# A change to a kernel

A Trainium2 kernel in raw Bass. Each change is traced through the code before it is run; then its result is given, and at the end why.

## The inputs

From the reference program:

~~~python
D_MODEL = 1024
BATCH = 1
SEQ = 512
DEPTH = 1
CHUNK = 64
HEAD_DIM = 64
RWKV_HEADS = 8
D_RWKV = RWKV_HEADS * HEAD_DIM
DECAY_LORA = 64
ICLR_LORA = 64
DECAY_SCALE = 0.606531
GN_EPS = 64e-5
ATT_HEADS = 8
D_ATT = ATT_HEADS * HEAD_DIM
IDX_HEADS = 8
IDX_DIM = 64
TOPK_MAX = 256
Q_BLOCK = 128
NORM_EPS = 1e-6
N_RWKV_COLS = 3 * D_RWKV + DECAY_LORA + ICLR_LORA + D_RWKV
N_DSA_COLS = 3 * D_ATT + D_ATT + IDX_HEADS * IDX_DIM + IDX_DIM + IDX_HEADS
N_MERGE_COLS = 2 * D_MODEL
N_IN = N_RWKV_COLS + N_DSA_COLS + N_MERGE_COLS
RWKV_SPLITS = (D_RWKV, 2 * D_RWKV, 3 * D_RWKV, 3 * D_RWKV + DECAY_LORA,
               3 * D_RWKV + DECAY_LORA + ICLR_LORA)
DSA_SPLITS = (D_ATT, 2 * D_ATT, 3 * D_ATT, 4 * D_ATT,
              4 * D_ATT + IDX_HEADS * IDX_DIM,
              4 * D_ATT + IDX_HEADS * IDX_DIM + IDX_DIM)
_first_inputs = first_inputs
_narrow_inputs = first_inputs
GRID_W = 64
CTX_LEN = 256
D_MIX = D_MODEL
CONV_CH = D_MIX // 2
CONV_WIDTH = 31
def setup_inputs(seed=0):
    out = dict(first_inputs(seed))
    for name, value in second_inputs(seed + 1).items():
        if name != "x":
            out[name + "_2"] = value
    for name, value in third_inputs(seed + 2).items():
        if name != "x":
            out[name + "_3"] = value
    return out
def setup_inputs(seed=0):
    import zlib
    import numpy as np
    out = dict(_drawn_inputs(seed))
    spreads = {}
    factors = {'q_gain': 5.89,
     'k_gain': 7.6,
     'b_mod_2': 2.92,
     'norm_mix_g_2': 8.0,
     'conv_b_2': 7.84,
     'conv_ln_g_2': 8.0,
     'conv_ln_b_2': 8.0,
     'rpb_2': 8.0,
     'norm_ffn_g_2': 6.184}
    for name, (base, spread) in spreads.items():
        noise = np.random.default_rng([zlib.crc32(name.encode()), seed]).standard_normal(out[name].shape)
        drawn = base * np.exp(spread * noise) if base else spread * noise
        out[name] = jnp.asarray(drawn.astype(out[name].dtype))
    for name, factor in factors.items():
        out[name] = (out[name] * factor).astype(out[name].dtype)
    return out
~~~

## The kernel

This version passes the check below. Parts that the changes do not touch are left out, as marked.

~~~python
from contextlib import ExitStack, nullcontext
import numpy as np
import concourse.bass as bass
from concourse import mybir
F32 = mybir.dt.float32
ALU = mybir.AluOpType
ACT = mybir.ActivationFunctionType
AXX = mybir.AxisListType.X
MUL, ADD, SUB, MAX, MIN = ALU.mult, ALU.add, ALU.subtract, ALU.max, ALU.min
P = 128
T = 512
D = 1024
KD = D // P
TB = T // P
L = 256
HD = 64
BIG = 1e30
BANKS = 8
RING = 4
# ... lines 20 to 31 left out
        self.sem, self.total, self.base = sem, 0, 0
# ... lines 33 to 35 left out
    def at(self, n):
        return self.base + n
# ... lines 38 to 40 left out
    def __call__(self, ins, sig=None, step=1):
# ... lines 42 to 46 left out
    def after(self, sig, n):
        self.eng.wait_ge(sig.sem, sig.at(n))
# ... lines 49 to 71 left out
    first = np.clip(query - 8, 0, 48)
# ... lines 73 to 90 left out
class Chip:
# ... lines 92 to 108 left out
        self.ps = ctx.enter_context(nc.psum_tensor("ps", [P, BANKS, 512], F32))
        self.S = {}
# ... lines 111 to 117 left out
        first = len(block1_plan(arrays) + block2_mixer_plan(arrays))
# ... lines 119 to 134 left out
    def meet(self, eng):
        for sem, n in self.ends:
# ... lines 137 to 140 left out
    def counter(self, name):
        if name not in self.S:
            self.S[name] = Counter(self.ctx.enter_context(self.nc.semaphore(name)))
# ... lines 144 to 146 left out
    def v(self, name, i=0, n=None):
        a, w = AT[name]
        return self.vec[:, a + i:a + i + (n or 1)]
# ... lines 150 to 157 left out
    def slot(self, i, n=1, kt=None):
# ... lines 159 to 165 left out
    def stream(self, sp, upto):
        upto = min(upto, len(self.plan))
        while self.issued < upto:
# ... lines 169 to 172 left out
            sources, kt, c = self.plan[i]
# ... lines 174 to 177 left out
            dst = self.block_view(i)
            for src, c0, n in sources:
                if len(src.shape) == 2:
                    dst = self.slots[self.slot_of[i]][:, 0:kt * c]
                    sp.dma_start(dst, src).then_inc(sig.sem, 16)
                elif src.shape[1] < kt:
                    sp.dma_start(dst[:, c0:c0 + src.shape[1], 0:n], src).then_inc(sig.sem, 16)
                else:
                    sp.dma_start(dst[:, :, c0:c0 + n], src).then_inc(sig.sem, 16)
# ... lines 187 to 192 left out
    def weight_parts(self, i):
        w = self.block_view(i)
# ... lines 195 to 202 left out
    def block_view(self, i):
        _, kt, c = self.plan[i]
        return self.slots[self.slot_of[i]][:, 0:kt * c].rearrange("p (k c) -> p k c", k=kt)
    def block_wait(self, eng, i):
        eng.wait_ge(*self.arrived[i])
def blocks(w, c0, c1):
    kt = w.shape[0] // P
    width = min(SLOT // kt, 512)
    out = []
    for c in range(c0, c1, width):
        n = min(width, c1 - c)
        out.append(([(w[:, c:c + n].rearrange("(k p) c -> p k c", p=P), 0, n)], kt, n))
    return out
def joined(w, parts):
# ... lines 217 to 221 left out
def nothing(*engine):
# ... lines 223 to 231 left out
def weight_sums(ch, i):
    return seq(*[weight_sum(ch, i, n) for n in range(4)])
def activation_sum(ch, n, source=None):
# ... lines 235 to 239 left out
def activation_sums(ch, source=None):
    return seq(*[activation_sum(ch, n, source) for n in range(4)])
PRODUCTS = (1, 6, 7, 5, 3, 4, 2)
PLAIN_FIRST = (1, 2, 6, 7, 5, 3, 4)
def seven_tiles(ch, tiles, b, natural, dst, before=None, plain_first=False):
# ... lines 245 to 247 left out
    def first(a, act, ps, sig):
        if before:
            before(a)
        a(act.copy(d11, ps.rearrange("p (m t) -> p m t", m=2)), None if plain_first else sig)
        if plain_first:
            a(act.copy(d12, ps.rearrange("p (m t) -> p m t", m=2)), sig)
    def add(*steps, after_copy=False):
        def part(v, dve, ps, sig):
            if after_copy:
                v.after(by_act, copied)
            for out, x, op in steps:
                got = ps.rearrange("p (m t) -> p m t", m=2)
                v(dve.tensor_tensor(out, x, got, op), sig if out is steps[-1][0] else None)
        return part
# ... lines 262 to 268 left out
def seven_into_stream(ch, tiles, b, n, source, room, gains=None):
# ... lines 270 to 274 left out
    def first(a, act, ps, sig):
        a(act.copy(u, taken(ps)), sig)
# ... lines 277 to 300 left out
STREAM_DONE = [2, 3, 0, 1, 6, 7, 4, 5]
def norm_beside_seven(norm, beside, summed=True):
# ... lines 303 to 309 left out
    beside.add(5, scalar=squares(6, norm.square(0), norm.square(1)), vector=None)
    beside.add(6, scalar=squares(7, norm.square(2), norm.square(3)), vector=norm.gather(1))
    beside.add(7, vector=seq(norm.gather(2), norm.gather(3)))
    beside.add(12, scalar=squares(13, norm.square(4), norm.square(5), norm.square_quarter(0)))
    beside.add(12, vector=seq(norm.gather(4), norm.gather(5)))
# ... lines 315 to 324 left out
def project(ch, nblocks, tiles, ahead=None, extra_sync=None, vector_first=None, vector_after=None, scalar_after=None,
            banks=BANKS, tensor_beside={}, vector_beside={}, scalar_beside={}, norm=None, normed_from=0, order=None, split=None,
            joined=None, early=None):
    nc = ch.nc
    first = ch.used
    R = banks
    order = order or list(range(R))
    if ahead is None:
        ahead = RING3 if first >= ch.third_block else RING
# ... lines 334 to 337 left out
    def shape(t):
        b, kind, where, src, ntok, _ = t
        c = ch.plan[first + b][2] if b is not None else P
        if kind == "T":
            return min(P, c - where), ntok
        if kind == "N":
            return P, c
        if isinstance(kind, tuple):
            return P, T if kind[0] == "W" else kind[2] - kind[1]
# ... lines 347 to 350 left out
    meet = nothing if joined else ch.meet
    with nullcontext(ch.block) as block:
        @block.sync
        def _(sp):
            meet(sp)
            if extra_sync:
                extra_sync(sp)
            ch.stream(sp, first + nblocks + ahead)
        @block.tensor
        def _(pe):
            last = -1
            if joined:
                pe.wait_ge(by_act.sem, by_act.at(0))
                pe.wait_ge(by_dve.sem, by_dve.at(0))
            meet(pe)
            tensor_beside.get(-1, nothing)(pe)
            if split:
                count, half_ready, between = split
                ch.block_wait(pe, first)
                half_ready(pe)
                for n in range(count):
                    _, _, where, src, ntok, _ = tiles[n]
                    for k in range(2):
                        pe.matmul(ch.ps[:, order[n], 0:ntok], ch.block_view(first)[:, k, where:where + P], src[:, k, 0:ntok],
                                  start=k == 0, stop=False)
                    between.get(n, nothing)(pe)
# ... lines 377 to 388 stand in the diff
                i = first + b if b is not None else None
                if b is not None and b != last:
                    ch.block_wait(pe, i)
                    last = b
                if n >= R:
                    if tiles[n - R][5][1] is not None:
                        pe.wait_ge(by_dve.sem, by_dve.at(int(nv[n - R])))
                    else:
                        pe.wait_ge(by_act.sem, by_act.at(int(na[n - R])))
                m, f = shape(t)
                bank = ch.ps[:, order[n % R], :]
                if kind == "X":
                    pe.wait_ge(by_act.sem, by_act.at(int(na[where])))
                    ins = pe.transpose(bank[:, 0:P], src, ch.m("ident"))
                    ins.then_inc(ready.sem, 1)
                    ready.total += 1
                    tensor_beside.get(n, nothing)(pe)
                    continue
                w = ch.block_view(i)
                _, kt, c = ch.plan[i]
                if kind[0] == "W":
                    a_, b_, need_w, need_h = product_operands(ch, i, kind[1], src)
                    if need_w:
                        pe.wait_ge(weight_ready.sem, 4 * ch.sum_order[i] + need_w)
                    if (norm or src is not None) and need_h:
                        pe.wait_ge(h_ready.sem, h_ready.at(need_h))
                    for j in range(2):
                        if j == 1 and n - 0.5 in tensor_beside:
                            tensor_beside[n - 0.5](pe)
                        for k in range(4):
                            if n == normed_from and j == 0 and norm:
                                norm.wait(pe, k)
                            if n == normed_from + 1 and j == 0 and norm and kind[1] == 2:
                                norm.wait(pe, 4 + k)
                            cols = slice(j * P, (j + 1) * P)
                            st, mv = (b_[:, k, cols], a_[:, k, :]) if kind[2] else (a_[:, k, cols], b_[:, k, :])
                            ins = pe.matmul(bank[:, j * L:(j + 1) * L], st, mv, start=k == 0, stop=k == 3)
                elif kind == "M":
                    for k in range(kt):
                        for g in range(4):
# ... lines 429 to 435 stand in the diff
                            norm.wait(pe, k)
                        if k and n - 1 + k / kt in tensor_beside:
                            tensor_beside[n - 1 + k / kt](pe)
                        if kind == "T":
                            ins = pe.matmul(bank[0:m, 0:f], w[:, k, where:where + m], src[:, k, 0:ntok],
                                            start=k == 0, stop=k == kt - 1)
                        else:
                            c0 = kind[1] if isinstance(kind, tuple) else 0
                            ins = pe.matmul(bank[0:m, 0:f], src[:, k, where:where + P], w[:, k, c0:c0 + f],
                                            start=k == 0, stop=k == kt - 1)
                ins.then_inc(ready.sem, 1)
                ready.total += 1
                tensor_beside.get(n, nothing)(pe)
        @block.scalar
        def _(act):
            a = Line(act, ch.S["scalar_step"])
            if joined and ch.vector_end:
                act.wait_ge(*ch.vector_end)
            meet(act)
# ... lines 455 to 458 left out
            scalar_beside.get(-1, nothing)(a, act)
            for n, t in enumerate(tiles):
                if t[5][0] is not None:
                    m, f = shape(t)
                    a.after(ready, n + 1)
                    t[5][0](a, act, ch.ps[0:m, order[n % R], 0:f], by_act)
                scalar_beside.get(n, nothing)(a, act)
# ... lines 466 to 469 left out
        def _(dve):
            v = Line(dve, ch.S["vector_step"])
            if joined and ch.scalar_before:
                dve.wait_ge(*ch.scalar_before)
            meet(dve)
# ... lines 475 to 478 left out
            vector_beside.get(-1, nothing)(v, dve)
            for n, t in enumerate(tiles):
                if t[5][1] is not None:
# ... lines 482 to 485 left out
                    t[5][1](v, dve, ch.ps[0:m, order[n % R], 0:f], by_dve)
                vector_beside.get(n, nothing)(v, dve)
# ... lines 488 to 490 left out
    ch.used = first + nblocks
# ... lines 492 to 497 left out
    dst, bias, first = band
# ... lines 499 to 503 left out
def modulated(ch, tiles, nblocks, bands):
# ... lines 505 to 508 left out
    for kind, i in sorted(place, key=place.get):
        b = place[kind, i]
        if kind == "main":
# ... lines 512 to 524 left out
    dst, bias, first = band
# ... lines 526 to 531 left out
def copy_to(out):
    return (lambda a, act, ps, sig: a(act.copy(out, ps), sig), None)
def act_to(out, func, **kw):
    return (lambda a, act, ps, sig: a(act.activation(out, ps, func, **kw), sig), None)
def inverse_root(a, act, out, src, scale, eps, done):
    a(act.activation(out, src, ACT.Ln, bias=eps, scale=scale))
# ... lines 538 to 542 left out
class Norm:
    def __init__(self, ch, src, dst, ntok, gain, shift, bank, sq, room, tag="", order=None, banded=False):
        self.order, self.banded = order or list(range(src.shape[1])), banded
        self.ch, self.src, self.dst, self.n, self.gain, self.bias = ch, src, dst, ntok, gain, shift
        self.kt, self.bank = src.shape[1], ch.ps[:, bank, 0:ntok]
        self.sq, self.rstd, self.tmp = sq[:, :, 0:ntok], room[:, 0, 0:ntok], room[:, 1:3, 0:ntok]
# ... lines 549 to 552 left out
    def square(self, k):
        def part(a, act):
            if k >= 4:
                a.after(self.gathered, k - 3)
            a(act.square(self.room(k), self.src[:, self.order[k], :]), self.squares)
# ... lines 558 to 563 left out
    def sum(self, pe):
        pe.wait_ge(self.gathered.sem, self.gathered.at(self.kt - 2))
        pe.matmul(self.bank, self.ch.m("ones"), self.room(0), start=True, stop=False)
        pe.wait_ge(self.squares.sem, self.squares.at(self.kt))
        pe.matmul(self.bank, self.ch.m("ones"), self.room(self.kt - 1), start=False, stop=True).then_inc(self.sums.sem, 1)
        self.sums.total += 1
    def square_quarter(self, i):
        n, cols = self.order[6], slice(i * L, (i + 1) * L)
        def part(a, act):
            a(act.square(self.tmp[:, i, :].rearrange("p (m t) -> p m t", m=2), self.src[:, n:n + 2, cols]), self.squares)
# ... lines 574 to 590 left out
    def root(self, a, act):
        a.after(self.sums, 1)
        inverse_root(a, act, self.rstd, self.bank, 1.0 / (P * self.kt), self.ch.eps[:, 0:1], self.rooted)
    def add_shift(self, a, act):
        for k in range(self.kt if self.bias is not None else 0):
# ... lines 596 to 600 left out
    def scale(self, v, dve):
        v.after(self.rooted, 1)
        for k in range(self.kt):
# ... lines 604 to 606 left out
            v(dve.scalar_tensor_tensor(out, self.src[:, k, :], self.gain[k], self.rstd, MUL, MUL), self.scaled)
# ... lines 608 to 610 left out
class ChainedNorm:
    def __init__(self, ch, gain, gain2, sq, order):
        self.ch, self.order, self.kt, self.sq = ch, order, KD, sq
        self.src, self.dst, self.g, self.g2 = ch.xT, ch.hT, gain, gain2
        self.sum_bank, self.turn_bank, self.both_rooms, self.first_room = (ch.ps[:, i, :] for i in (0, 1, 6, 7))
        self.columns, self.both = ch.sm[:, 0:16].rearrange("p (k c) -> p k c", c=2), ch.sm[:, 16:24]
        self.r1, self.t, self.r2, self.half = (ch.sm[:, 168 + 4 * i:172 + 4 * i] for i in range(4))
        self.rows = sq[0:2, 0, :]
# ... lines 619 to 628 left out
    def square(self, k):
        def part(a, act):
            if k >= 4:
                a.after(self.sums, k - 3)
            a(act.square(self.sq[:, k % 4, :], self.src[:, self.order[k], :]), self.squares)
        return part
    def sum(self, k):
        def part(pe):
# ... lines 637 to 639 left out
            pe.matmul(self.sum_bank[0:2, :], self.columns[:, self.order[k], :], self.sq[:, k % 4, :], start=k == 0,
# ... lines 641 to 643 left out
    def copy_sums(self, a, act):
        a.after(self.sums, KD)
        a(act.copy(self.rows, self.sum_bank[0:2, :]), self.copied)
# ... lines 647 to 699 left out
def seq(*parts):
    def run(*engine):
        for part in parts:
            part(*engine)
    return run
class Beside:
    def __init__(self):
        self.tensor, self.scalar, self.vector = {}, {}, {}
    def add(self, where, tensor=None, scalar=None, vector=None):
        place = int(np.floor(where))
        for parts, key, part in ((self.tensor, where, tensor), (self.scalar, place, scalar),
                                 (self.vector, place, vector)):
            if part:
                parts[key] = seq(parts[key], part) if key in parts else part
    def project(self, ch, nblocks, tiles, **options):
        project(ch, nblocks, tiles, tensor_beside=self.tensor, scalar_beside=self.scalar,
                vector_beside=self.vector, **options)
def beside_stream(norm, n0=0):
# ... lines 718 to 723 left out
    kt = norm.kt
# ... lines 725 to 730 left out
def block1_start(ch, block):
    nc, A, ps = ch.nc, ch.A, ch.ps
    got_vec, got_masks, got_rest = ch.counters("vectors_loaded", "masks_loaded", "other_masks_loaded")
    got_x = ch.counters(*[f"x_loaded{i}" for i in range(4)])
    zeroed, conditions, squares, gathered, sums, rooted, rows, staged, turned, ready = ch.counters(
        "conditions_zeroed", "conditions_ready", "norm_squares", "norm_gathered", "norm_sums", "norm_root", "ada_rows",
        "rows_staged", "rows_turned", "h_ready")
# ... lines 738 to 740 left out
        ch.free_at[b] = (rows.sem, rows.at(n + 1))
    @block.sync
    def _(sp):
        def load(dst, src, got):
            sp.dma_start(dst, src).then_inc(got.sem, 16)
# ... lines 746 to 753 left out
    def modulation(pe, n):
        w = ch.block_view(ada[n])
# ... lines 756 to 767 left out
    def _(pe):
# ... lines 769 to 788 left out
    def _(act):
# ... lines 790 to 801 left out
        for n in range(4):
            a.after(rows, n + 1)
            a(act.copy(ch.mstage[:, n, :], ps[:, 4 + n % 2, 0:P]), staged)
    @block.vector
    def _(dve):
# ... lines 807 to 818 left out
        for n, first in enumerate(ADA_ORDER):
# ... lines 820 to 834 left out
def block1_rwkv_projection(ch):
# ... lines 836 to 838 left out
    for dst, first, b in outs:
# ... lines 840 to 858 left out
    at = [woven.index(t) for group in groups for t in group]
    beside = Beside()
    load = rwkv_prepare(ch, beside, at[1:5], at[5:9], at[13:17])
    with nullcontext(ch.block) as block:
        early = block1_start(ch, block)
        beside.project(ch, 16, woven, banks=4, ahead=1, extra_sync=load, joined=block, early=early)
def rwkv_prepare(ch, beside, k_at, r_at, g_at):
    ps = ch.ps
# ... lines 867 to 869 left out
    before, cum, inverse = ch.slot(8), ch.slot(5), ch.slot(10)
    aux = ch.counter("aux_loaded")
    (sq_ready, th_ready, products, lora_out, roots, cum_ready, exps, cml_ready, bonus_in) = ch.counters(
# ... lines 873 to 875 left out
    def load(sp):
        for dst, src in ((wup[0:64, :], ch.A["w_up"]), (wup[64:128, :], ch.A["a_up"])):
            sp.dma_start(dst, src).then_inc(aux.sem, 16)
            aux.total += 16
    def product(pe, *args):
        pe.matmul(*args, start=True, stop=True).then_inc(products.sem, 1)
        products.total += 1
# ... lines 883 to 907 left out
    def sigmoids(first):
        def part(a, act):
            for j in (first, first + 1):
                for i, (out, bias) in enumerate(((before, "w0"), (key, "a0"))):
                    a.after(products, 2 * j + i + 1)
# ... lines 913 to 915 left out
    def key_roots(a, act):
        for j in range(4):
            a.after(products, 9 + j)
# ... lines 919 to 937 left out
    def keys(v, dve):
# ... lines 939 to 956 left out
    def bonus(v, dve):
        for j in range(4):
            v.after(products, 13 + j)
# ... lines 960 to 965 left out
    beside.add(r_at[1], None, None, keys)
# ... lines 967 to 969 left out
    return load
def rwkv_within_chunks(ch):
    nc, ps = ch.nc, ch.ps
    nT, bT = ch.slot(4), ch.slot(6)
    vN, nN = ch.slot(11), ch.rslot(7)
    w1T, w2 = ch.slot(0), ch.slot(1)
    order = [0, 2, 1, 3, 4, 6, 5, 7]
    place = {h: q for q, h in enumerate(order)}
    room = ch.ring.rearrange("p r n -> p (r n)").rearrange("p (i n) -> p i n", n=2048)
# ... lines 979 to 984 stand in the diff
    def group(i, g):
        return room[:, i, g * 512:(g + 1) * 512].rearrange("p (n t) -> p n t", t=64)
    def keys(h, c):
        return slice(64 * (h % 2), 64 * (h % 2) + 64), h // 2, slice(c * 64, (c + 1) * 64)
    def wide(mask):
        return mask.unsqueeze(1).to_broadcast([P, 8, 64])
    plain = [("copy", D2, XD, D_), ("copy", XD2, D_, XD), ("copy", D_, XD2, D2), ("both", None, D2, None),
             ("add", INV, D_, INV), ("copy", D2, XD, D_), ("add", INV, D2, INV), ("copy", XD2, INV, "I"),
             ("copy", D2, XO, XD2), ("add", D_, D2, INV), ("add", D_, D2, D_), ("add", D_, D2, D_),
             ("copy", XD, LK, D_), ("w2", None, XD, "v")]
    with nullcontext(ch.block) as block:
        @block.tensor
        def _(pe):
            n = 0
            ch.meet(pe)
            rows_left = iter(range(16))
            def turn_rows():
# ... lines 1002 to 1006 left out
                for j in range(4):
                    ins = pe.transpose(ps[:, R + i % 2, j * P:(j + 1) * P],
# ... lines 1009 to 1011 left out
            def free(unit):
                if unit >= R:
                    pe.wait_ge(evacuated.sem, evacuated.at(unit - R + 1))
            def ready(ins):
                ins.then_inc(products.sem, 1)
                products.total += 1
            for q in (0, 1, 4, 5):
                free(n + 1)
                for s in range(4):
                    for par in range(2):
                        for e in range(2):
                            rows, j, tok = keys(order[q + 2 * e], 2 * s + par)
                            ins = pe.matmul(ps[64 * par:64 * par + 64, (n + e) % R, s * P:(s + 1) * P], nT[rows, j, tok],
                                            ch.W[rows, 6:8, j * 512 + tok.start:j * 512 + tok.stop], start=True, stop=True)
                            if s == 3 and par == 1:
# ... lines 1027 to 1029 left out
            for g in (0, 2):
                free(n + 1)
                for jj in range(2):
                    for s in range(4):
                        for par in range(2):
                            for e in range(2):
                                rows, j, tok = keys(order[2 * (g + e) + jj], 2 * s + par)
                                ins = pe.matmul(ps[64 * par:64 * par + 64, (n + e) % R,
                                                   (4 * jj + s) * 64:(4 * jj + s + 1) * 64],
                                                bT[rows, j, tok], nT[rows, j, tok], start=True, stop=True)
                                if jj == 1 and s == 3 and par == 1:
# ... lines 1041 to 1045 left out
            for how, _, left, right in plain:
                if how == "w2":
                    pe.wait_ge(copied.sem, copied.at(8))
                for unit in range(8 if how == "both" else 4):
                    g = unit // 2 if how == "both" else unit
                    pe.wait_ge(evacuated.sem, evacuated.at(before[g]))
                    free(n)
                    bank = n % R
                    for q in (unit,) if how == "both" else (2 * unit, 2 * unit + 1):
                        h = order[q]
                        for s in range(4):
                            for par in range(2):
                                rows = slice(64 * par, 64 * par + 64)
# ... lines 1059 to 1061 left out
                                else:
                                    k = 4 * (q % 2) + s
                                    cols = slice(k * 64, (k + 1) * 64)
                                    moving = (ch.half_mask("I")[rows] if right == "I" else
                                              vN[rows, s, h * HD:(h + 1) * HD] if right == "v" else mat(right, par, q, s))
                                ins = pe.matmul(ps[rows, bank, cols], mat(left, par, q, s), moving, start=True, stop=True)
# ... lines 1068 to 1070 left out
                    if unit == 0:
                        turn_rows()
                before = list(after)
            for jp in range(2):
                free(n + 1)
                for jj in range(2):
                    for s in range(4):
                        for e in range(2):
                            for par in range(2):
                                odd = (e + par) % 2
                                h = 2 * (2 * jp + jj) + odd
                                ins = pe.matmul(ps[64 * odd:64 * odd + 64, (n + par) % R,
                                                   (4 * jj + s) * 64:(4 * jj + s + 1) * 64],
                                                nN[64 * par:64 * par + 64, s, h * HD:(h + 1) * HD],
                                                mat(D_, par, place[h], s), start=True, stop=True)
# ... lines 1086 to 1091 stand in the diff
            ch.meet(act)
# ... lines 1093 to 1098 stand in the diff
            v = Line(dve, ch.S["vector_step"])
            n = 0
            ch.meet(dve)
            for q in (0, 2, 1, 3, 4, 6, 5, 7):
                v.after(products, n + 1)
                both = room[:, D_:LK + 1:LK, q * 256:(q + 1) * 256].rearrange("p i (s t) -> p s i t", t=64)
                mask = ch.half_mask("L16", 2).rearrange("p (i t) -> p i t", t=64)
                v(dve.tensor_tensor(both, ps[:, n % R, :].rearrange("p (s i t) -> p s i t", i=2, t=64),
                                    mask.unsqueeze(1).to_broadcast([P, 4, 2, 64]), MUL), evacuated)
                n += 1
            for g in range(4):
                v.after(products, n + 1)
                bank = ps[:, n % R, :].rearrange("p (n t) -> p n t", t=64)
                v(dve.tensor_tensor(group(XD, g), bank, wide(ch.half_mask("U16")), MUL))
                v(dve.tensor_tensor(group(XO, g), bank, wide(ch.half_mask("Uoff")), MUL))
                v(dve.tensor_tensor(group(INV, g), group(XD, g), wide(ch.half_mask("I")), ADD), evacuated)
                n += 1
            for how, out, _, _ in plain:
                for unit in range(8 if how == "both" else 4):
                    v.after(products, n + 1)
                    bank = ps[:, n % R, :].rearrange("p (n t) -> p n t", t=64)
                    if how == "both":
                        pair = ps[:, n % R, :].rearrange("p (s i t) -> p i s t", i=2, t=64)
                        inv, xd = (room[:, i, unit * 256:(unit + 1) * 256].rearrange("p (s t) -> p s t", t=64)
                                   for i in (INV, XD))
                        v(dve.tensor_tensor(inv, pair[:, 1], inv, ADD))
                        v(dve.tensor_copy(xd, pair[:, 0]), evacuated)
                    elif how == "copy":
                        v(dve.tensor_copy(group(out, unit), bank), evacuated)
                    elif how == "add":
                        v(dve.tensor_tensor(group(out, unit), bank, group(INV, unit), ADD), evacuated)
                    else:
                        h = order[2 * unit]
# ... lines 1132 to 1143 stand in the diff
    w1T, u = ch.slot(0), ch.slot(1)
    bN, kN, vN = ch.slot(9), ch.slot(10), ch.slot(11)
    states = [ch.rpiece(c)[:, 0:256].rearrange("p (j v) -> p j v", v=HD) for c in range(8)]
    tmp = ch.rpiece(8)[:, 0:256].rearrange("p (j v) -> p j v", v=HD)
    end = ch.sm[:, 64:96].rearrange("p (j c) -> p j c", c=8)
    u_sum, u_ready, s_sum, s_ready = ch.counters("u_sum", "u_ready", "state_sum", "state_ready")
    v_keys = ch.slot(4)
    def key_values(c):
        def part(pe):
            s, rows = c // 2, slice(64 * (c % 2), 64 * (c % 2) + 64)
            if c >= 2:
                pe.wait_ge(s_ready.sem, s_ready.at(c))
            for j in range(4):
                for e in range(2):
                    cols = slice((2 * j + e) * HD, (2 * j + e + 1) * HD)
                    pe.matmul(ps[64 * e:64 * e + 64, 6 + c % 2, j * HD:(j + 1) * HD], kN[rows, s, cols], vN[rows, s, cols],
                              start=j == 0, stop=False, skip_group_check=True)
        return part
    def read_state(c):
        def part(pe):
            rows = slice(64 * (c % 2), 64 * (c % 2) + 64)
            pe.wait_ge(s_ready.sem, s_ready.at(c + 1))
# ... lines 1166 to 1172 stand in the diff
    def write_state(c):
        def part(pe):
            s, rows = c // 2, slice(64 * (c % 2), 64 * (c % 2) + 64)
            if c > 0:
                pe.wait_ge(u_ready.sem, u_ready.at(c))
            for j in range(4):
                for e in range(2):
                    cols = slice((2 * j + e) * HD, (2 * j + e + 1) * HD)
                    ins = pe.matmul(ps[64 * e:64 * e + 64, 6 + c % 2, j * HD:(j + 1) * HD], bN[rows, s, cols],
                                    u[rows, s, cols], start=False, stop=j == 3, skip_group_check=True)
            ins.then_inc(s_sum.sem, 1)
            s_sum.total += 1
        return part
    def update(v, dve):
        v(dve.memset(states[0], 0.0), s_ready)
        for c in range(8):
# ... lines 1189 to 1195 stand in the diff
                v.after(s_sum, c + 1)
                got = ps[:, 6 + c % 2, 0:256].rearrange("p (j v) -> p j v", v=HD)
# ... lines 1198 to 1211 stand in the diff
    u, vN, yT = ch.slot(1), ch.slot(11), ch.slot(2)
    states = [ch.rpiece(c)[:, 0:256].rearrange("p (j v) -> p j v", v=HD) for c in range(8)]
    mb = [ch.rpiece(9 + i).rearrange("p (s t) -> p s t", t=P) for i in range(4)]
    mI = ch.m4("mUI")
    cen, sq = ch.slot(0), [ch.rpiece(9 + i) for i in range(4)]
    q, k = ch.slot(9), ch.slot(10)
    grams, masked, y_sum, y_out, sums, cen_out, sq_out, roots = ch.counters(
        "grams", "grams_masked", "y_sum", "y_out", "y_means", "y_centred", "y_squares", "y_roots")
    B0 = 2
# ... lines 1221 to 1236 left out
    def pair_output(j):
        def part(pe):
# ... lines 1239 to 1242 left out
            for c in range(8):
                for e in range(2):
                    rows = slice(64 * e, 64 * e + 64)
                    pe.matmul(ps[rows, bank, c * 64:(c + 1) * 64], states[c][rows, j, :], rdT[rows, j, c * 64:(c + 1) * 64],
                              start=c == 0, stop=False, skip_group_check=True)
            for s in range(4):
                cols = slice(s * P, (s + 1) * P)
                for i, rows_of in enumerate((u, vN)):
                    for e in range(2):
                        rows, hc = slice(64 * e, 64 * e + 64), slice((2 * j + e) * HD, (2 * j + e + 1) * HD)
# ... lines 1253 to 1278 left out
    def centre(v, dve):
        for j in range(4):
            v.after(sums, j + 1)
            v(dve.scalar_tensor_tensor(cen[:, j, :], ps[:, B0 + j, :], -1.0 / HD, yT[:, j, :], MUL, ADD), cen_out)
# ... lines 1283 to 1290 left out
    def take_output(j):
        def part(a, act):
            a.after(y_sum, j + 1)
            a(act.copy(yT[:, j, :], ps[:, B0 + 4 + j % 2, :]), y_out)
# ... lines 1295 to 1299 left out
    def take_roots(a, act):
        for j in range(4):
            a.after(sums, 5 + j)
            a(act.activation(sq[j], ps[:, B0 + j, :], ACT.Ln, bias=ch.eps[:, 1:2], scale=1.0 / HD))
# ... lines 1304 to 1306 left out
    beside = Beside()
# ... lines 1308 to 1312 left out
    beside.add(4, seq(*[mean(j) for j in range(4)]), None, centre)
    beside.add(4.5, None, square)
    beside.add(4.5, seq(*[square_mean(j) for j in range(4)]), take_roots, finish)
    tiles = [(3 * b, "T", j * P, ch.hT, T, copy_to(dst[:, j, :])) for b, dst in ((0, q), (1, k)) for j in range(4)]
    beside.project(ch, 4, tiles, banks=2, ahead=1)
def head_norm(ch, beside, places, tiles, mask, width, bank, sq, rt, eps_col=0):
    ps = ch.ps
# ... lines 1320 to 1350 left out
    for i, n in enumerate(places[:len(tiles)]):
# ... lines 1352 to 1354 left out
class Attention:
    def __init__(self, ch, units, scale, bank, width, room, sinks=False):
        self.ch, self.units, self.scale, self.sinks = ch, units, scale, sinks
# ... lines 1358 to 1360 left out
        self.bank = bank
        wide = room.rearrange("p k t -> p (k t)")
        self.S = [wide[:, i * 768:(i + 1) * 768] for i in range(3)]
# ... lines 1364 to 1369 left out
        self.N = len(units)
        self.turns = self.N + 5
        self.group, g = [], 0
        for u in units:
# ... lines 1374 to 1380 left out
    def score(self, pe, i):
        if i < self.N:
            u = self.units[i]
            if i >= 2:
                pe.wait_ge(self.softened.sem, self.softened.at(i - 1))
                if self.units[i - 2]["plain"]:
                    pe.wait_ge(self.plain_scaled.sem, self.plain_scaled.at(i - 1))
            for k, c0 in u["keys"]:
# ... lines 1389 to 1392 left out
    def tensor(self, i):
        def part(pe):
# ... lines 1395 to 1397 left out
            if 2 <= i < self.N + 2:
                u = self.units[i - 2]
# ... lines 1400 to 1407 left out
            if 3 <= i < self.N + 3:
                u, gi = self.units[i - 3], self.group[i - 3]
# ... lines 1410 to 1419 left out
    def vector(self, i):
        def part(v, dve):
            if i < self.N:
                u, s, stat = self.units[i], self.S[i % 3], self.st[:, i % 4, :]
# ... lines 1424 to 1440 left out
            if 1 <= i < self.N + 1:
# ... lines 1442 to 1478 left out
    def spread(self, beside, places, first=0):
        for n, i in enumerate(range(first, self.turns)):
            beside.add(places[min(n, len(places) - 1)], self.tensor(i), self.scalar(i), self.vector(i))
class PairAttention:
    def __init__(self, ch, pairs, scale, bank, rooms, cols, lag=2, between={}, sets=1):
        self.ch, self.pairs, self.scale, self.bank, self.sets = ch, pairs, scale, bank, sets
# ... lines 1485 to 1488 left out
        self.S, self.pT = pieces[0:2 * self.depth], pieces[2 * self.depth:2 * self.depth + 4]
# ... lines 1490 to 1493 left out
        self.N = len(pairs)
# ... lines 1495 to 1554 left out
    def vector(self, i):
        def part(v, dve):
            if i < self.N:
# ... lines 1558 to 1561 left out
                for a in range(2):
                    b, w = u["bias"][a], u["biased"]
                    S, got = self.S[2 * (i % self.depth) + a][:, 0:w], self.scored(i, a)[:, 0:w]
                    if len(b.shape) == 3:
                        S, got = (x.rearrange("p (n c) -> p n c", c=b.shape[2]) for x in (S, got))
# ... lines 1567 to 1599 left out
    def spread(self, beside, places):
        for i in range(self.turns):
            where = places[min(i, len(places) - 1)]
# ... lines 1603 to 1623 left out
    tiles = [(0, "T", j * P, ch.hT, T, copy_to(iq[:, j, :])) for j in range(4)]
    keyed = (keys_and_weights, None)
    tiles += [(1, "T", 0, ch.hT, T, keyed)]
    tiles, n = modulated(ch, tiles, 2, bands2(ch, 5, 10))
    beside = Beside()
# ... lines 1629 to 1633 left out
    beside.project(ch, n, tiles, banks=6)
def dsa_scores(ch):
    ps = ch.ps
# ... lines 1637 to 1640 left out
    units = [(s, h) for s in range(1, 4) for h in range(8)]
# ... lines 1642 to 1686 left out
    pairs, both = [], (slice(0, 64), slice(64, 128))
# ... lines 1688 to 1697 left out
    beside = Beside()
    att = PairAttention(ch, pairs, HD ** -0.5, 3, [ch.slot(0, 2).rearrange("p k t -> p (k t)"), ch.spare[:, :]], T)
    att.spread(beside, [-1] * 2 + halves(0, 8))
    beside.project(ch, 2, tiles, banks=3)
# ... lines 1702 to 1711 left out
    tiles = [(2 * i + 1, "T", j * P, ch.hT, T, act_to(ga[:, 4 * i + j, :], ACT.Sigmoid)) for i in range(2) for j in range(4)]
    bands = gate_bands(ch) + bands2(ch, 10, 12)
    rows = [(b, "M", 0, None, T, copy_to(ch.mstage[:, i, :])) for i, b in enumerate((2, 4, 5, 6))]
    tiles = gates + tiles[0:4] + rows[0:1] + tiles[4:8] + rows[1:4]
    tiles += [turn_beside_choice(ch, band, i, m) for i, (band, m) in enumerate(zip(bands, (8, 13, 14, 15)))]
    project(ch, 7, tiles, banks=4, tensor_beside={-1: score_tensor}, scalar_beside={-1: score_scalar},
            vector_beside={-1: score_vector}, vector_after=dsa_select(ch))
    merged, gb, y, yb, tmp = ga, ch.slot(0, 2), ch.slot(2), ch.slot(11), ch.slot(9)
    tiles = []
# ... lines 1721 to 1724 left out
            tiles.append((b, "T", j * P, y, T, (None, part)))
# ... lines 1726 to 1728 left out
    tiles, beside, opened = [], Beside(), ch.counter("f_sigmoids")
# ... lines 1730 to 1734 left out
        seven_tiles(ch, tiles, b, False, dst, plain_first=b == 0)
        for n, quarter in ([(1, 0), (4, 3), (5, 1), (6, 2)] if b == 0 else quarters_done(b)):
            beside.add(7 * b + n, scalar=silu_quarter(ch, dst[quarter], 6 * b + n, ACT.Sigmoid, opened))
    tiles = [t[0:3] + (ch.hT,) + t[4:] for t in tiles]
# ... lines 1739 to 1747 left out
            tiles.append((2 + b, "T", j * P, yb, T, (None, part)))
    beside.project(ch, 4, tiles)
    tiles = []
# ... lines 1751 to 1758 left out
    beside = Beside()
# ... lines 1760 to 1771 left out
    beside.add(2, scalar=context_squares)
    beside.add(3, vector=context_gathers)
    beside.add(4, context.sum, seq(context.root, context.add_shift, norm.warm), context.scale)
    beside.project(ch, 2, tiles, banks=6, extra_sync=load)
# ... lines 1776 to 1791 left out
def conv_taps(ch, vpad, y, j):
    def run(v, dve):
        for w in range(31):
            src, tap = vpad[:, j, w:w + T], ch.v("conv_w_2", 4 * w + j)
# ... lines 1796 to 1803 left out
    ps = ch.ps
# ... lines 1805 to 1857 left out
def neighbourhood_attention(ch, block, finish_convolution):
# ... lines 1859 to 1870 left out
    pairs, both = [], (slice(0, 64), slice(64, 128))
    for j in range(4):
        def close(line, dve, ps, sig, j=j):
            line(dve.tensor_copy(by_token(out[:, j, :]), by_band(ps)), sig)
        for s, (group, near) in enumerate(((0, v[0:2]), (1, shifted[0:2]), (3, shifted[1:3]), (4, v[2:4]))):
            kind = (0, 1, 1, 2)[s]
            bias = [tab[(2 * j + a) % 4][:, 256 * kind:1024].rearrange("p (n c) -> p n c", c=256)[:, ::3 - kind, :]
                    for a in range(2)]
            pairs.append(dict(
                q=[q[rows, j, s * P:(s + 1) * P] for rows in both], k=[k[rows, j, :] for rows in both],
                keys=[(0, 64 * group, 256), (256, T, L)], bias=bias, biased=T, cols=T,
# ... lines 1882 to 1885 left out
    ch.free_at[block] = (multiplied.sem, multiplied.at(2))
# ... lines 1887 to 1906 left out
    beside = Beside()
# ... lines 1908 to 1911 left out
    beside.project(ch, 0, [], extra_sync=load)
# ... lines 1913 to 1931 left out
    tiles = [(0, "T", j * P, hcT, L, copy_to(k[:, j, T:T + L])) for j in range(4)]
# ... lines 1933 to 1936 left out
        tiles.append((1, "T", j * P, ch.hT, T, copy_to(a_[:, j, :])))
        def part_a(a, act, ps, sig, j=j):
            a(act.activation(sig_g[:, j, :], ps, ACT.Sigmoid), sig)
        def part_v(v_, dve, ps, sig, j=j):
            v_(dve.tensor_tensor(by_token(vpad[:, j, 15:15 + T]), by_band(a_[:, j, :]), by_band(sig_g[:, j, :]), MUL), sig)
        tiles.append((2, "T", j * P, ch.hT, T, (part_a, part_v)))
    tiles += [(0, "T", j * P, ch.hT, T, copy_to(k[:, j, 0:T])) for j in range(4)]
    tiles += [(3, "T", j * P, ch.hT, T, copy_to(q[:, j, :])) for j in range(4)]
# ... lines 1945 to 1952 left out
    tiles += [(4, "N", s * P, ch.hT, T, (take_values(s), None)) for s in range(4)]
    (total, square_total), (square, take_root, finish), (centre, scale) = conv_norm(ch, y, ch.slot(5), ch.slot(6), 7)
    vector_beside = {5 + 2 * j: conv_taps(ch, vpad, y, j) for j in range(4)}
    project(ch, 5, tiles, banks=7, vector_first=clear_ends,
            vector_after=seq(clear_context_bias(ch, norm), scale_table(ch, 0), scale_table(ch, 1), centre, scale), norm=norm,
            normed_from=4, ahead=2, extra_sync=load_tables, tensor_beside={20: total, 22: square_total},
            scalar_beside={20: square, 22: take_root}, vector_beside=vector_beside)
    neighbourhood_attention(ch, ch.used - 1, finish)
    both, tiles, out = ch.slot(7, 2), [], ch.used
# ... lines 1962 to 1983 left out
    beside = Beside()
    norm_beside_seven(norm, beside, summed=False)
# ... lines 1986 to 1992 left out
    beside.add(5, vector=seq(weigh, gain_pairs))
    with nullcontext(ch.block) as block:
        beside.project(ch, 2, tiles, banks=6, ahead=RING + 1, extra_sync=load)
        ch.keep_parts(ch.ring[:, 3, :], [ch.spare[:, 0:2048], ch.spare[:, 2048:4096]])
        rows = route(ch, norm, block, len(tiles))
# ... lines 1998 to 2008 left out
def route(ch, norm, block, ntiles):
    ps = ch.ps
# ... lines 2011 to 2028 left out
    def _(sp):
# ... lines 2030 to 2034 left out
    def _(pe):
# ... lines 2036 to 2093 left out
    def _(act):
# ... lines 2095 to 2111 left out
    def _(dve):
# ... lines 2113 to 2139 left out
def experts(ch, block, rows_there, gains_there):
    nc, ps = ch.nc, ch.ps
# ... lines 2142 to 2149 left out
    rows = ch.slot(4)[:, 1, :]
# ... lines 2151 to 2153 left out
    first = ch.used
# ... lines 2155 to 2176 left out
    def _(sp):
        ch.stream(sp, first + 12 * E_ + RING3)
    @block.tensor
    def _(pe):
# ... lines 2181 to 2317 left out
    def _(act):
# ... lines 2319 to 2347 left out
    def _(dve):
# ... lines 2349 to 2373 left out
        def add(e, some=range(8)):
            for i in some:
                n = (LAST_ORDER if e == E_ - 1 else scatter_order)[i]
                v.after(scattered, 8 * e + i + 1)
                v(dve.scalar_tensor_tensor(ch.xT[:, n, :], ps[:, scatter_banks(e, i // 2)[i % 2], :],
                                           ch.mod2[:, 40 + n, 0:1], ch.xT[:, n, :], MUL, ADD), added)
# ... lines 2380 to 2403 left out
    def _(pool):
# ... lines 2405 to 2408 left out
    ch.used = first + 12 * E_
# ... lines 2410 to 2431 left out
    ps = ch.ps
# ... lines 2433 to 2491 left out
    beside.add(1, scalar=deviation)
# ... lines 2493 to 2495 left out
def window_attention(ch):
# ... lines 2497 to 2505 left out
    units = []
# ... lines 2507 to 2612 left out
def even_layer(ch):
# ... lines 2614 to 2633 left out
    norm = Norm(ch, ch.xT, ch.hT, T, [ch.v("norm_g_odd_3", i) for i in range(8)], None, 7, ch.slot(9), ch.slot(0),
                order=STREAM_DONE)
# ... lines 2636 to 2660 left out
def head_scaled(ch, v, dve, h, done):
    root = head_roots(ch)[1][:, 4 * h:4 * h + 4].unsqueeze(2).to_broadcast([P, 4, P])
    out, got = (x.rearrange("p (s v) -> p s v", v=P) for x in (ch.slot(8)[:, h, :], ch.ps[:, 3 + h % 2, :]))
    v(dve.tensor_tensor(out, got, root, MUL), done)
def odd_tail(ch, G):
# ... lines 2666 to 2669 left out
    banks = (5, 6, 7, 3)
# ... lines 2671 to 2701 left out
def odd_group(ch, G, norm, block):
# ... lines 2703 to 2781 left out
    def products(i):
# ... lines 2783 to 2882 left out
    def step(i):
        def part(v, dve):
            for d in range(2):
                c = i if d == 0 else 7 - i
                new = state(d, c + 1 if d == 0 else c - 1)
                got = ps[:, 3 + d, :].rearrange("p (h v) -> p h v", v=P)
# ... lines 2889 to 2960 left out
def odd_layer(ch, norm):
# ... lines 2962 to 2964 left out
    return add_to_stream(ch, ch.slot(4), 8, 1, Norm(
        ch, ch.xT, ch.xT, T, [ch.v("final_norm_g_3", i) for i in range(8)], None, 7, ch.slot(0), ch.slot(1)),
        {-1: seq(gate(0), gate(1), scale(2), scale(3), gate(2), gate(3))}, roots, tensor_first=seq(turn(0), turn(1)),
        order=[0, 1, 2, 6, 3, 4, 5], split=(4, heads(2), {1: seq(turn(2), turn(3)), 3: heads(4)}))
# ... lines 2969 to 2993 left out
def write_out(ch, norm, out):
    done = ch.counter("output_written")
    rows = out.rearrange("(k p) t -> p k t", p=P)
    with nullcontext(ch.block) as block:
        @block.scalar
        def _(act):
# ... lines 3000 to 3002 left out
        def _(dve):
# ... lines 3004 to 3006 left out
        def _(sp):
# ... lines 3008 to 3055 left out
~~~

## The check

Each version is built for the chip and then run in the instruction-level simulator with its race detector on. The run must end, and the outputs must be finite and agree with the reference within bounds. A version can fail by a data race, a semaphore race, a deadlock, NaN or inf, wrong values, a read of memory that it has not written, or a refusal by the build. The simulator fills memory that was never written with NaN and refuses most reads of bytes that still belong to an earlier tile.

## Change 1, to the kernel above

~~~diff
--- before.py
+++ after.py
@@ -377,12 +377,15 @@
             if early:
                 count, half_ready, between = early
                 for n in range(count):
-                    b, _, where, src, ntok, _ = tiles[n]
+                    b, kind, where, src, ntok, _ = tiles[n]
                     ch.block_wait(pe, first + b)
                     for k in range(4):
                         half_ready(pe, k)
-                        pe.matmul(ch.ps[:, order[n], 0:ntok], ch.block_view(first + b)[:, k, where:where + P], src[:, k, 0:ntok],
-                                  start=k == 0, stop=False)
+                        w = ch.block_view(first + b)[:, k, :]
+                        if kind == "N":
+                            pe.matmul(ch.ps[:, order[n], 0:T], src[:, k, where:where + P], w, start=k == 0, stop=False)
+                        else:
+                            pe.matmul(ch.ps[:, order[n], 0:ntok], w[:, where:where + P], src[:, k, 0:ntok], start=k == 0, stop=False)
                     between.get(n, nothing)(pe)
             for n, t in enumerate(tiles):
                 b, kind, where, src, ntok, ev = t
@@ -429,7 +432,8 @@
                             ins = pe.matmul(bank[32 * g:32 * g + 32, 0:P], ch.csil[:, k, :],
                                             w[:, k, g * P:(g + 1) * P], start=k == 0, stop=k == kt - 1)
                 else:
-                    for k in range(2 if split and n < split[0] else 4 if early and n < early[0] else 0, kt):
+                    begin = 2 if split and n < split[0] else 4 if early and n < early[0] else 0
+                    for k in range(begin, kt):
                         if early and n == 0:
                             early[1](pe, k)
                         if n == normed_from and norm:
@@ -979,6 +983,7 @@
     D_, XD, XO, LK, D2, XD2, INV = range(7)
     products, evacuated, turned, copied = ch.counters("chunk_products", "chunk_evacuated", "turned", "turned_copied")
     R, ends = 6, []
+    units = 8 + 4 + 13 * 4 + 8 + 4
     pairs = [(ch.slot(2), vN), (ch.slot(4), nN), (ch.slot(6), ch.slot(9)), (ch.slot(7), ch.slot(10))]
     def mat(i, par, q, s):
         return room[64 * par:64 * par + 64, i, q * 256 + s * 64:q * 256 + s * 64 + 64]
@@ -1086,6 +1091,7 @@
                                 if jj == 1 and s == 3 and e == 1:
                                     ready(ins)
                 n += 2
+            pe.wait_ge(evacuated.sem, evacuated.at(units - 4))
         @block.scalar
         def _(act):
             a = Line(act, ch.S["scalar_step"])
@@ -1093,6 +1099,12 @@
             for i in range(16):
                 a.after(turned, i + 1)
                 a(act.copy(pairs[i // 4][1][:, i % 4, :], ps[:, R + i % 2, :]), copied)
+            for jp in range(2):
+                for par in range(2):
+                    unit = units - 4 + 2 * jp + par
+                    a.after(products, unit + 1)
+                    rows = w1T[:, 2 * jp:2 * jp + 2, :].rearrange("p j (s q t) -> p j s q t", q=2, t=64)[:, :, :, par, :]
+                    a(act.copy(rows, ps[:, unit % R, :].rearrange("p (j s t) -> p j s t", j=2, t=64)))
             ends.append(a.last)
         @block.vector
         def _(dve):
@@ -1132,12 +1144,6 @@
                         rows = w2.rearrange("p s (h v) -> p h s v", v=HD)[:, h:h + 3:2]
                         v(dve.tensor_copy(rows, ps[:, n % R, :].rearrange("p (j s v) -> p j s v", j=2, v=HD)), evacuated)
                     n += 1
-            for jp in range(2):
-                for par in range(2):
-                    v.after(products, n + 1)
-                    rows = w1T[:, 2 * jp:2 * jp + 2, :].rearrange("p j (s q t) -> p j s q t", q=2, t=64)[:, :, :, par, :]
-                    v(dve.tensor_copy(rows, ps[:, n % R, :].rearrange("p (j s t) -> p j s t", j=2, t=64)), evacuated)
-                    n += 1
             ch.left(ends[0], v.last)
 def rwkv_chain(ch):
     nc, ps = ch.nc, ch.ps
@@ -1166,7 +1172,7 @@
             for j in range(4):
                 for e in range(2):
                     keys = slice(64 * e, 64 * e + 64)
-                    ins = pe.matmul(ps[rows, 4 + e, j * HD:(j + 1) * HD], w1T[keys, j, c * 64:(c + 1) * 64], states[c][keys, j, :], start=True, stop=True)
+                    ins = pe.matmul(ps[rows, e, j * HD:(j + 1) * HD], w1T[keys, j, c * 64:(c + 1) * 64], states[c][keys, j, :], start=True, stop=True)
             ins.then_inc(u_sum.sem, 1)
             u_sum.total += 1
         return part
@@ -1189,7 +1195,7 @@
             s, rows = c // 2, slice(64 * (c % 2), 64 * (c % 2) + 64)
             if c > 0:
                 v.after(u_sum, c)
-                got = ps[rows, 4:6, 0:256].rearrange("p e (j v) -> p j e v", v=HD)
+                got = ps[rows, 0:2, 0:256].rearrange("p e (j v) -> p j e v", v=HD)
                 part = u[rows, s, :].rearrange("p (j e v) -> p j e v", e=2, v=HD)
                 v(dve.tensor_tensor(part, got, part, ADD), u_ready)
             if c < 7:
@@ -1198,14 +1204,14 @@
                 v(dve.tensor_tensor(tmp, got, states[c], ADD))
                 v(dve.tensor_tensor(states[c + 1], tmp, end[:, :, c:c + 1].to_broadcast([P, 4, HD]), MUL), s_ready)
     beside = Beside()
-    beside.add(-1, seq(key_values(0), write_state(0), key_values(1)), None, update)
-    places = [-0.5, -0.25, 0.25, 0.5, 1.0, 1.25, 1.75, 1.75, 2.25, 2.25, 2.75, 2.75, 3]
+    beside.add(-1, None, None, update)
     for c in range(1, 8):
-        beside.add(places[2 * c - 2], read_state(c))
+        beside.add(c / 2 - 0.75, read_state(c))
         if c < 7:
-            beside.add(places[2 * c - 1], write_state(c) if c == 6 else seq(write_state(c), key_values(c + 1)))
+            beside.add(c / 2 - 0.5, write_state(c) if c == 6 else seq(write_state(c), key_values(c + 1)))
     tiles = [(0, "N", s * P, ch.hT, T, copy_to(v_keys[:, s, :])) for s in range(4)]
-    beside.project(ch, 1, tiles, banks=2, ahead=4)
+    begun = seq(ch.meet, key_values(0), write_state(0), key_values(1))
+    beside.project(ch, 1, tiles, banks=2, order=[4, 5], ahead=4, extra_sync=ch.meet, joined=ch.block, early=(1, nothing, {0: begun}))
 def rwkv_output(ch):
     nc, ps = ch.nc, ch.ps
     rdT, bT, kdT, bonus, gate = ch.slot(5), ch.slot(6), ch.slot(7), ch.slot(8), ch.slot(3)
~~~

### Trace

1. Hunks in order.
 - Early loop of `project`: unpacks `kind`; an "N" tile now runs `src[:, k, where:where+P]` against `w` into `ps[:, order[n], 0:T]`.
 - `begin`: the same expression under a name.
 - `units = 8+4+13*4+8+4`.
 - Tensor tail of `rwkv_within_chunks`: a new wait on `evacuated`.
 - Scalar: four copies into `w1T`, from `ps[:, unit % R]`, after `products`.
 - Vector: the same four copies removed, with their `evacuated` increments.
 - `read_state` and `update`: banks 4, 5 become 0, 1.
 - Chain schedule: new places; `begun` holds the meet; `order=[4, 5]`, `joined`, `early`, `extra_sync=ch.meet`.

2. Unit count. The vector loops take 8 units (q), then 4 groups. `plain` has 14 entries, one of them "both": 13*4+8 = 60. That makes 72, and the tail adds 4, so `units` = 76. The tensor side agrees: four q trips of 2, two g trips of 2, 60, and two jp trips of 2. The scalar's units are 72, 73, 74, 75, in banks 0, 1, 2, 3, with waits on `products` 73 to 76. Tensor reaches 76, because `ready(ins)` runs twice per jp.

3. Do waits on `evacuated` still resolve with four fewer increments? The vector now gives 72. The tail calls `free(73)`, needing 73-6+1 = 68, and `free(75)`, needing 70. The new wait asks for 76-4 = 72. All are reachable. Do the vector's units wait for the scalar? They wait only for `products`, so no cycle arises there. The scalar's tail copies come after its 16 `turned` copies, which that queue already had to finish. Closed.

4. Which unit does each tail copy read? Unit 72+2*jp+par is the tensor's `(n + par) % R` with n = 72+2*jp. `rows` selects q=par, as the removed lines did. The copy reads PSUM and writes SBUF on ScalarE, which is legal. Every product read passes `a.after(products, unit + 1)`. No printed line reads slot 0 earlier in this phase. Bank conflict: the vector may still read banks 4 or 5 for units 70, 71 while the scalar reads bank 0, so the banks differ. Bank 0's previous unit was 66, and `free(73)` needs 68, which covers units up to 67. Banks 2 and 3 held 68 and 69, covered by `free(75)` at 70. Closed.

5. Early matmuls. The chain has count 1 and tile 0 = `(0, "N", 0, ch.hT, T, ...)`. They write bank `order[0]` = 4 before the meet. Bank 4's last unit is 70 (70 % 6 = 4), read by the vector. Can the matmul meet that read? `pe.wait_ge(evacuated.sem, evacuated.at(units - 4))` requires 72, so units 70 and 71 are out. The scalar may still be reading banks 0 to 3, which are different banks. This closes the hazard that the PSUM page of the Trainium skill describes as a collision per bank and quadrant.

6. Shapes and accumulation. The block has kt=8; the printed tile has T=512 outputs, and the columns must be 512 as the unchanged "N" path writes `0:f` with f=c and copies into `v_keys[:, s, :]`. Early does k=0..3 with `start=k == 0`, then `begin` = 4 and k=4..7 with start False and stop at 7. The interleaved `key_values` go to banks 6 and 7 and `read_state(1)` to banks 0 and 1, so no `first_mm` clears bank 4. `half_ready` is `nothing`, which takes any arguments, and `early[1](pe, k)` also goes through. Closed.

7. Places. Keys hit when `n - 1 + k / kt` matches, or at integer n.
 - Read 1: -0.25, n=0, k=6, still within 4..7.
 - Write 1 and keys 2: 0.0, found by `get(0)`.
 - Read 2: 0.25 is n=1, k=2; write 2: 0.5, k=4.
 - Middle, c=4: 1.25 and 1.5, n=2, k=2 and 4.
 - Last, c=7: 2.75 is n=3, k=6; c=6 writes at 2.5.
 Every part is emitted. The order is keys 0, write 0, keys 1, read 1, write 1, keys 2, read 2. `read_state(1)` waits `s_ready` 2, given after `s_sum` 1 from write 0. `key_values(2)` waits `s_ready` 2. `write_state(1)` waits `u_ready` 1, after `u_sum` 1. No cycle.

8. Banks 0 and 1 in the chain. `read_state(1)` first writes them; `ch.meet` in `begun` has waited for `ends`, which `ch.left(ends[0], v.last)` sets. `ends.append(a.last)` now comes after the four copies, so the scalar's reads of banks 0 to 3 and its writes of `w1T` precede `read_state`. Later, `read_state(c+1)` waits `s_ready.at(c + 2)`, given on the vector after `update`'s read of banks 0, 1 for c. Tile outputs use 4 and 5; tile 2 in bank 4 waits `by_act` for tile 0. Banks 6, 7: the `turned` copies precede the meet. Closed.

9. SP: `extra_sync(sp)` runs the meet before `ch.stream`, so loads keep their old order. `block_wait(pe, first)` sits before the tensor meet, but SP's path to that load does not wait for the early matmuls. Closed.

10. Vector start. With `joined`, `meet` is `nothing`, yet `update` begins with `dve.memset(states[0], 0.0)` in ring piece 0. The tail products read `mat(D_, ...)` in the ring up to unit 75. The vector's own last wait is `products` 72, and it no longer waits for the tail. If piece 0 lies in D_, is the memset ordered after those reads? The only candidate is `dve.wait_ge(*ch.scalar_before)`. If that is the scalar end just passed to `ch.left`, it follows `products` 76, and the tensor reads are done. If it is an older mark, the memset can overrun unit 72's operand. The lines that set `scalar_before` are left out.

11. Scalar start. It waits `ch.vector_end`, then copies tile 0 to `v_keys` = slot 4 after `ready`. Slot 4's old contents (`nT`) were read by products long before, and tile 0's end follows the full tensor meet. Closed. `update`'s other writes wait `u_sum` or `s_sum`, both after the tensor meet.

12. Weighing. Counts, banks, places and accumulation all close. The riskiest new access is the memset of `states[0]` before any full meet on the vector; the printed closing line is `dve.wait_ge(*ch.scalar_before)`, paired with `ends.append(a.last)` placed after the moved copies. Its exact value is unprinted, so a data race there is the main residual possibility. The early bank 4 write is closed by the added wait for 72. The forecast is a pass, with a data race as the alternative.

Verdict before the run: it passes the check (chance of passing: 69 in 100).

### Result

The version passed the check. It also gave the right result on a Trainium2 chip.

## Why change 1 passed

A near version failed with a data race:

~~~text
PsumBankConflict: PSUM bank conflict (core 0): Activation READ(ps) and the earlier DVE READ(ps) both use PSUM bank 2, partitions 0-31, and nothing orders them: the earlier instruction is DVE instruction #198 and engine Activation is only synchronized with DVE instructions through #194.
Prior Instruction I-2697 : DVE TensorCopy wait:S[chunk_products]>=85 out=[dt.float32@work_set+2048:[[24576, 128], [128, 2], [512, 4], [1, 64]]] in=[dt.float32@ps_set+1024:[[4096, 128], [1, 512]]]  update:S[chunk_evacuated]++1
[cut]
~~~

From that version to this one:

~~~diff
--- before.py
+++ after.py
@@ -984,5 +984,5 @@
     products, evacuated, turned, copied = ch.counters("chunk_products", "chunk_evacuated", "turned", "turned_copied")
     R, ends = 6, []
-    units = 8 + 4 + 12 * 4 + 8 + 4
+    units = 8 + 4 + 13 * 4 + 8 + 4
     pairs = [(ch.slot(2), vN), (ch.slot(4), nN), (ch.slot(6), ch.slot(9)), (ch.slot(7), ch.slot(10))]
     def mat(i, par, q, s):
@@ -1173,5 +1173,5 @@
                 for e in range(2):
                     keys = slice(64 * e, 64 * e + 64)
-                    ins = pe.matmul(ps[rows, 4 + e, j * HD:(j + 1) * HD], w1T[keys, j, c * 64:(c + 1) * 64], states[c][keys, j, :], start=True, stop=True)
+                    ins = pe.matmul(ps[rows, e, j * HD:(j + 1) * HD], w1T[keys, j, c * 64:(c + 1) * 64], states[c][keys, j, :], start=True, stop=True)
             ins.then_inc(u_sum.sem, 1)
             u_sum.total += 1
@@ -1196,5 +1196,5 @@
             if c > 0:
                 v.after(u_sum, c)
-                got = ps[rows, 4:6, 0:256].rearrange("p e (j v) -> p j e v", v=HD)
+                got = ps[rows, 0:2, 0:256].rearrange("p e (j v) -> p j e v", v=HD)
                 part = u[rows, s, :].rearrange("p (j e v) -> p j e v", e=2, v=HD)
                 v(dve.tensor_tensor(part, got, part, ADD), u_ready)
@@ -1212,5 +1212,5 @@
     tiles = [(0, "N", s * P, ch.hT, T, copy_to(v_keys[:, s, :])) for s in range(4)]
     begun = seq(ch.meet, key_values(0), write_state(0), key_values(1))
-    beside.project(ch, 1, tiles, banks=2, ahead=4, extra_sync=ch.meet, joined=ch.block, early=(1, nothing, {0: begun}))
+    beside.project(ch, 1, tiles, banks=2, order=[4, 5], ahead=4, extra_sync=ch.meet, joined=ch.block, early=(1, nothing, {0: begun}))
 def rwkv_output(ch):
     nc, ps = ch.nc, ch.ps
~~~

Four tail copies move from the vector engine to the scalar engine, so that engine must name its PSUM units by a constant. The vector loops take 8 + 4 units and `plain` takes 13*4 + 8, or 72 in all. The tail adds 4, and `units` = 76 makes the scalar read units 72 to 75 in banks 0 to 3, after products 73 to 76. Bank 0 and bank 1 are free because `free(n + 1)` with n = 72 asks for 68 evacuations. Banks 2 and 3 are free at 70.

The near version had `12 * 4`, giving 72. Its scalar copies began at unit 68, bank 2, waiting for the same product as the vector's w2 copy of unit 68. The message names that copy: its input starts at element 1024, which is bank 2, and its output has the w2 shape. Its wait of 85 fits 69 plus a base of 16 (likely). The rule is the message's, and the PSUM page agrees: two engines reading one bank and quadrant collide.

The same constant sets the tensor wait, `evacuated.at(units - 4)`: 72 now, 68 before. With it, `order=[4, 5]` puts the early matmul in bank 4, whose reader, unit 70, is done. With the corrected count and the default order, the early matmul would go to bank 0, which the scalar could still be reading for unit 72 (not run); the near version's own scalar copies read units 68 to 71, in banks 2 to 5.

The trace in hindsight. Step 2 decided it: 72 + 4 = 76 recounts correctly against the 14 `plain` entries, and it is exactly the number the near version had wrong. Step 5 closes the early matmul. Step 4 is incomplete: beside banks 4 and 5 the vector may also still read banks 2 and 3 (units 68, 69) while the scalar reads bank 0; the conclusion stands. Step 10 rested on the left-out lines that set `scalar_before`, and step 8 on those of `ch.meet`; the simulator result settles both there. Step 12 ranked the memset as riskiest, while the near version's run points to the unit count.

To carry over. When PSUM evacuations move to another engine and are addressed by a total-unit constant, recount every unit from the loops and check both the bank it selects and the wait derived from it.
